# A change to a kernel

A Trainium2 kernel in raw Bass. Each change is traced through the code before it is run; then its result is given, and at the end why.

## The inputs

From the reference program:

~~~python
D_MODEL = 1024
BATCH = 1
SEQ = 512
DEPTH = 2
HEAD_DIM = 64
A_Q_HEADS = 8
A_KV_HEADS = 2
WINDOW = 128
ROPE_DIM = HEAD_DIM // 4
ROPE_THETA = 500000.0
B_HEADS = 4
B_DK = 64
B_DV = 64
C_HEADS = 4
C_DK = 64
C_DV = 64
CONV_WIDTH = 4
CHUNK = 64
D_FF = -(-8 * D_MODEL // (3 * 256)) * 256
D_MIX = A_Q_HEADS * HEAD_DIM + B_HEADS * B_DV + C_HEADS * C_DV
C_CONV_CH = C_HEADS * (2 * C_DK + C_DV)
IN_SIZES = (A_Q_HEADS * HEAD_DIM, A_KV_HEADS * HEAD_DIM, A_KV_HEADS * HEAD_DIM,
            B_HEADS * B_DK, B_HEADS * B_DK, B_HEADS * B_DV, B_HEADS * B_DV,
            C_CONV_CH, C_HEADS * C_DV, C_HEADS, C_HEADS)
D_IN = sum(IN_SIZES)
NORM_EPS = 1e-6
GRID_W = 64
CTX_LEN = 256
A_HEADS = 8
A_HEAD_DIM = 64
ROPE_THETA_2 = 10000.0
Q_BLOCK = 128
B_HEAD_DIM = 128
B_CHUNK = 128
B_CONV = 3
POOL_WINDOWS = (2, 4, 8, 16)
POOL_GROUP = D_MODEL // 4
N_EXPERTS = 16
EC_FACTOR = 2
D_EXPERT = 1024
A_Q = A_HEADS * A_HEAD_DIM
A_KV = A_KV_HEADS * A_HEAD_DIM
def setup_inputs(seed=0):
    out = dict(first_inputs(seed))
    for name, value in second_inputs(seed + 1).items():
        if name != "x":
            out[name + "_2"] = value
    return out
def setup_inputs(seed=0):
    import zlib
    import numpy as np
    out = dict(_drawn_inputs(seed))
    spreads = {}
    factors = {'attn_q_norm': 8.0,
     'attn_k_norm': 8.0,
     'attn_sinks': 8.0,
     'hgrn_out_norm': 5.556,
     'gdn_out_norm': 7.043,
     'ctx_2': 3.091,
     'g_norm1_2': 8.0,
     'g_norm2_2': 6.673,
     'g_qnorm_2': 8.0,
     'g_knorm_2': 8.0,
     'g_hnorm_2': 8.0,
     'g_final_2': 2.965}
    for name, (base, spread) in spreads.items():
        noise = np.random.default_rng([zlib.crc32(name.encode()), seed]).standard_normal(out[name].shape)
        drawn = base * np.exp(spread * noise) if base else spread * noise
        out[name] = __import__('jax').numpy.asarray(drawn.astype(out[name].dtype))
    for name, factor in factors.items():
        out[name] = (out[name] * factor).astype(out[name].dtype)
    return out
~~~

## The kernel

This version passes the check below. Parts that the changes do not touch are left out, as marked.

~~~python
from contextlib import ExitStack
import numpy as np
import concourse.bass as bass
from concourse import mybir
ALU = mybir.AluOpType
# ... lines 6 to 11 stand in the diff
KB = D // P
T = 512
NT = T // P
TC = 256
NC = TC // P
FF = 2816
FB = FF // P
E = 16
CAP = 2 * T // E
EPS = 1e-6
RING = 8
PANEL = 2048
# ... lines 24 to 29 left out
PAD = 8
# ... lines 31 to 42 left out
    rope = np.zeros((P, P))
# ... lines 44 to 58 left out
    half = 8
    freq = np.zeros(P)
# ... lines 61 to 63 left out
    first = {}
# ... lines 65 to 72 left out
    even = {}
# ... lines 74 to 82 left out
        lo, hi = w // 2, w - 1 - w // 2
# ... lines 84 to 87 left out
    at, n = {}, 0
    for name, a in tables.items():
        at[name] = (n, n + a.shape[1])
# ... lines 91 to 130 left out
        self.weights, self.layer, self.v, self.cond, self.to = weights, layer, v, cond, to
# ... lines 132 to 139 left out
class Due:
    def __init__(self, sem):
        self.sem, self.n = sem, {}
    def __call__(self, name, steps=1):
        key = TAKES.get(name, name)
        self.n[key] = self.n.get(key, 0) + steps
        return self.sem[name], self.n[key]
STOP = 9
SIGNALS = {
# ... lines 149 to 153 left out
    "lb": "VectorE: difference of the bounds' logits", "lb_exp": "ScalarE: its exponential",
# ... lines 155 to 160 stand in the diff
    "proj": "ScalarE: that block in SBUF", "y": "TensorE: a block of the mixer's output", "y_used": "VectorE: added to x",
# ... lines 162 to 213 left out
    "e_down": "TensorE: a pair's output", "y_sb": "ScalarE: in SBUF", "pooled": "VectorE: a pooled group",
# ... lines 215 to 244 stand in the diff
        slot_in = [ctx.enter_context(nc.semaphore(f"slot_in{r}")) for r in range(RING)]
        def const(name):
            return consts[:, general[name][0]:general[name][1]]
        def table(where, name):
            return stage_tables[:, where[name][0]:where[name][1]]
        def param(name, k=None):
            lo, hi = par[name]
            return params[:, lo:hi] if k is None else params[:, lo + k:lo + k + 1]
        def cut(buffer, start, size, **shape):
            v = buffer[:, start:start + size]
            if not shape:
                return v
            names_ = " ".join(shape)
            return v.rearrange(f"p ({names_}) -> p {names_}", **shape)
        cond = cut(small, 0, 8 * 8, v=8, k=8)
        mod = cut(small, 64, 96, w=2, v=6, k=8)
        coef = cut(small, 160, 32, w=4, k=8)
# ... lines 262 to 265 left out
        ones, ident, halves = const("ones"), const("ident"), const("halves")
# ... lines 267 to 273 left out
        rope_a, rope_b = two(work, 3072), two(work, 4096)
# ... lines 275 to 285 left out
        g_al, g_X = four(proj_all, 0), four(proj_all, 2048)
# ... lines 287 to 291 left out
        g_rhs, g_vnew, g_stmp = work[:, 7424:7680], work[:, 6144:6400], cut(work, 6400, 256, b=2, e=P)
# ... lines 293 to 295 left out
        x_ctx, h_ctx = cut(mixflat, 2048, 2048, k=KB, t=TC), cut(mixflat, 0, 2048, k=KB, t=TC)
# ... lines 297 to 301 left out
        e_krep, e_vtok = cut(hbuf, 0, 1536, g=2, t=768), cut(hbuf, 1536, 768, j=6, f=P)
        e_prob, e_probT = cut(work, 0, 1536, i=2, k=768), cut(work, 1536, 1536, i=2, j=6, q=P)
        e_tok = cut(work, 3072, 2048, n=4, f=T)
# ... lines 305 to 307 left out
        m_wt_raw, m_kw, m_tmp = (cut(proj_all, 1024 * i, 1024, i=8, t=P) for i in range(3))
        m_raw = stats[:, 0:96]
        m_ig, m_lf, m_b, m_a, m_tot = (cut(stats, 96 + 48 * i, 48, d=2, n=24) for i in range(5))
        (m_n, m_prev, m_M, m_end, m_neg, m_wi, m_floor, m_ws, m_dec, m_rs, m_rm, m_am, m_u, m_v) = (
            stats[:, 336 + 8 * i:344 + 8 * i] for i in range(14))
        r_aff, r_gt, r_eq, r_sel, r_slot, r_tmp = (cut(stats, 64 * i, 64, n=4, e=E) for i in range(6))
        r_top, r_need, r_max, r_thr = stats[:, 384:392], stats[:, 392:408], stats[:, 408:412], stats[:, 412:428]
        r_affT, r_thr_rows = two(work, 6144), work[:, 7168:7296]
        h_tok, sel = cut(mixflat, 0, 4096, n=4, f=D), cut(work, 0, 4096, n=4, c=D)
        r_pg, x_sel, e_act = work[:, 6144:7168], cut(work, 4096, 1024, k=KB, c=P), work[:, 5120:6144]
# ... lines 318 to 343 stand in the diff
            for e in range(0, E, 2):
                for w in ("w_exp_gate", "w_exp_up", "w_exp_down"):
                    for j in range(4):
                        for s in range(2):
                            v = a[w][l, e + s, 2 * j * P:(2 * j + 2) * P, :]
                            panels.append((v.rearrange("(k p) n -> p k n", p=P), 2, D))
# ... lines 350 to 365 stand in the diff
        def make_link(eng, name):
            count = [0]
            def link(ins):
                count[0] += 1
                ins.then_inc(sem[name], 1)
                eng.wait_ge(sem[name], count[0])
            return link
        block = ctx.enter_context(nc.Block())
        @block.sync
        def _(sp):
            for n, (src, k, width) in enumerate(panels):
                if n >= RING:
                    sp.wait_ge(sem["panel_used"], n - RING + 1)
                sp.dma_start(slot(n), src).then_inc(slot_in[n % RING], 16)
                if n == 0:
                    sp.dma_start(x, a["xT"].rearrange("(k p) t -> p k t", p=P)).then_inc(sem["x_in"], 16)
# ... lines 382 to 388 stand in the diff
                    i.then_inc(sem[signal], 1)
# ... lines 390 to 395 stand in the diff
                    t.then_inc(sem[signal], 1)
            def panel():
                n = at[0]
# ... lines 399 to 404 stand in the diff
                for i, vec in enumerate(plan):
                    w = [panel() for _ in range(4)]
                    for k in range(KB):
                        for g in range(4):
                            mm(ps[32 * g:32 * g + 32, i % 2, 0:256], creps[vec.cond][:, k, :], w[g][:, k, :],
                               k == 0, k == KB - 1, "mod_row" if k == KB - 1 and g == 3 else None)
                    free[0] += 4
                    if i:
                        mod_columns(i - 1)
                mod_columns(len(plan) - 1)
                due("mod_ready", 2)
            def mod_columns(i):
# ... lines 417 to 419 left out
                for j in range(2):
# ... lines 421 to 448 stand in the diff
                    mm(ps[:, 4 + b % 2, 0:t], halves, gn_sq[:, b % 2, 0:t], True, True, "gn_sum")
                due("gn", n)
            def rope(n, rot):
                def rotate(b):
                    pe.wait_ge(*due("gn"))
                    if b >= 2:
                        pe.wait_ge(*due("roped"))
                    mm(ps[:, 6 + b % 2, :], rot, proj[:, b, :], True, True, "rot")
                for b in range(n):
                    pe.wait_ge(*due("gn_sq"))
                    mm(ps[:, 4 + b % 2, :], halves, gn_sq[:, b % 2, :], True, True, "gn_sum")
                    if b:
                        rotate(b - 1)
                rotate(n - 1)
                due("roped", 2)
            def windows():
# ... lines 465 to 471 left out
                def scores(hd):
                    q = slice(hd % 2 * 64, hd % 2 * 64 + 64)
                    if hd >= 2:
                        pe.wait_ge(*due("smax"))
                    for n in range(NT):
                        mm(ps[:, hd % 2 * 2 + n // 2, n % 2 * 256:n % 2 * 256 + 256],
                           proj[q, hd // 2, n * P:n * P + P], krep[q, hd // 4, n * P:n * P + 256],
                           True, True, "score" if n == NT - 1 else None)
                def turns(hd):
                    pe.wait_ge(*due("pexp"))
                    for n in range(NT):
                        for j in range(2):
                            turn(ps[:, 4 + n // 2, (n % 2 * 2 + j) * P:(n % 2 * 2 + j) * P + P],
                                 prob[:, hd % 2, n, j * P:j * P + P], "probT" if n == NT - 1 and j else None)
# ... lines 486 to 493 left out
                               j == (0 if n else 1), j == 1, "w_att" if n == NT - 1 and j else None)
# ... lines 495 to 505 stand in the diff
# ... lines 506 to 548 left out
            def delta():
# ... lines 550 to 614 left out
                for c in range(NT):
# ... lines 616 to 619 left out
                    pe.wait_ge(*due("g_rhs"))
# ... lines 621 to 630 left out
                    for b in range(2):
# ... lines 632 to 658 stand in the diff
                pe.wait_ge(*due("stage", 3))
            def project_even():
                n_c = 0
                for m in range(23):
                    width = P if m < 22 else 16
                    if m % 2 == 0:
                        if m:
                            free[0] += 1
                        w = panel()
# ... lines 668 to 675 stand in the diff
# ... lines 676 to 684 left out
            def attention():
# ... lines 686 to 693 left out
                def scores(i):
                    hd, n = i // NT, i % NT
                    r = slice(hd % 2 * 64, hd % 2 * 64 + 64)
                    for b, (lo, hi) in enumerate(((0, 512), (512, 768))):
                        mm(ps[:, i % 2 * 2 + b, 0:hi - lo], proj[r, hd // 2, n * P:n * P + P],
                           e_krep[r, hd // 4, lo:hi], True, True, "score" if b else None)
                def turns(i):
                    if i >= 2:
                        pe.wait_ge(*due("mixed"))
                    bank = 4 + i % 2 * 2
                    for j in range(6):
                        turn(ps[:, bank + j // 4, j % 4 * P:j % 4 * P + P], e_prob[:, i % 2, j * P:j * P + P],
                             "probT" if j == 5 else None)
# ... lines 707 to 722 stand in the diff
                pe.wait_ge(*due("mixed", 2))
                to_features(e_tok)
            def mlstm():
# ... lines 726 to 782 left out
            def experts(l):
# ... lines 784 to 873 left out
                pe.wait_ge(*due("down_x", unread[0]))
# ... lines 875 to 877 left out
            def pooling():
                w = panel()
                for g in range(4):
                    pe.wait_ge(*due("pooled"))
                    for m in range(2):
                        for k in range(2):
                            mm(ps[:, 2 * g + m, :], w[:, 2 * g + k, m * P:m * P + P], proj[:, 8 + 2 * g + k, :],
                               k == 0, k == 1, "down" if k else None)
# ... lines 886 to 892 stand in the diff
# ... lines 893 to 903 left out
# ... lines 904 to 912 stand in the diff
# ... lines 913 to 917 left out
            def moe_layer(l):
# ... lines 919 to 921 left out
# ... lines 922 to 948 stand in the diff
# ... lines 949 to 957 left out
        def _(act):
            due = Due(sem)
            link = make_link(act, "act_step")
            f = act.activation
            act.dma_start(consts[:, :], a["general"]).then_inc(sem["const_in"], 16)
            act.dma_start(params[:, :], a["params"]).then_inc(sem["const_in"], 16)
            act.preload_act_table_set("natural_log_exp_and_others")
            def to(signal, ins):
                ins.then_inc(sem[signal], 1)
# ... lines 967 to 972 stand in the diff
                to("cond_exp", i)
            def mod_row(i):
                act.wait_ge(*due("mod_row"))
# ... lines 976 to 983 stand in the diff
                        act.wait_ge(*due("sq_sum"))
                    to("sq", f(sq[:, k % 2, 0:t], x_[:, k, :], ACT.Square))
                act.wait_ge(*due("sq_sum", 2))
                link(f(rstd[:, 1, 0:t], ps[:, 4, 0:t], ACT.Ln, scale=1.0 / D, bias=EPS))
                to("rstd", f(rstd[:, 0, 0:t], rstd[:, 1, 0:t], ACT.Exp, scale=-0.5))
                for k in range(KB):
# ... lines 990 to 1000 stand in the diff
# ... lines 1001 to 1063 left out
            def delta(l):
# ... lines 1065 to 1102 left out
                for c in range(NT):
                    act.wait_ge(*due("g_vn"))
# ... lines 1105 to 1107 left out
            def conv_silu(n, name):
# ... lines 1109 to 1114 left out
                    mod_row(b)
# ... lines 1116 to 1128 stand in the diff
                    width = P if m < 22 else 16
                    act.wait_ge(*due("lin"))
                    to("proj", f(proj[0:width, m, :], ps[0:width, m % 4, :], ACT.Copy))
                    if m in CTX_BLOCKS:
                        act.wait_ge(*due("lin_c"))
                        to("proj_c", f(ctx_proj(n_c)[0:width, :], ps[0:width, 4 + n_c % 4, 0:TC], ACT.Copy))
                        n_c += 1
            def attention():
                for i in range(4):
                    act.wait_ge(*due("krep"))
                    g, c = i // 2, i % 2
                    dst = e_krep[:, g, 0:TC] if c else e_krep[:, g, TC:TC + T]
# ... lines 1141 to 1149 left out
                def tokens_out(i):
# ... lines 1151 to 1157 stand in the diff
                    if i < 8 * NT - 1:
# ... lines 1159 to 1206 left out
            def experts():
# ... lines 1208 to 1221 left out
                def selected():
                    act.wait_ge(*due("x_sel"))
# ... lines 1224 to 1233 left out
                    to("y_sb", f(y_store[:, p, :], ps[:, 4:6, :].rearrange("p b f -> p (b f)"), ACT.Copy))
# ... lines 1235 to 1242 stand in the diff
                barrier()
# ... lines 1244 to 1255 left out
                barrier()
# ... lines 1257 to 1267 stand in the diff
            act.dma_start(positions, a["positions"].partition_broadcast(P)).then_inc(sem["const_in"], 16)
            act.wait_ge(sem["const_in"], 64)
# ... lines 1270 to 1279 left out
            def moe_layer(w):
                barrier()
                norm(x, h, coef[:, 1, :], mod[:, w, 3, :])
                barrier()
# ... lines 1284 to 1294 stand in the diff
                barrier()
# ... lines 1296 to 1299 left out
                conv_even()
# ... lines 1301 to 1313 stand in the diff
                act.wait_ge(*due("h", 0))
            act.dma_start(out.rearrange("(k p) t -> p k t", p=P), h if STOP > 4 else x).then_inc(sem["stored"], 16)
            act.wait_ge(sem["stored"], 16)
        @block.vector
        def _(dve):
            due = Due(sem)
            link = make_link(dve, "dve_step")
            tt, ts, stt = dve.tensor_tensor, dve.tensor_scalar, dve.scalar_tensor_tensor
            def to(signal, ins):
                ins.then_inc(sem[signal], 1)
            def barrier():
                dve.drain().then_inc(sem["stage"], 1)
                dve.wait_ge(*due("stage", 3))
            def inverse_of_one_plus(v):
                link(ts(v, v, 1.0, None, ALU.add))
                link(dve.reciprocal(v, v))
# ... lines 1330 to 1341 left out
            def mod_column(plan, n):
# ... lines 1343 to 1350 left out
                if n == len(plan) - 1:
# ... lines 1352 to 1362 stand in the diff
                    dve.wait_ge(*due("pos_in", 16))
# ... lines 1364 to 1378 left out
            def rope(gains, cos_, sin_):
                n = len(gains)
                for b in range(n):
                    dve.wait_ge(*due("gn_rstd"))
                    to("gn", stt(out=proj[:, b, :], in0=proj[:, b, :], scalar=gains[b], in1=gn_rstd[:, b % 2, :],
                                 op0=ALU.mult, op1=ALU.mult))
                    due("gn")
                    dve.wait_ge(*due("rot"))
                    link(tt(rope_b[:, 0, :], ps[:, 6 + b % 2, :], sin_, ALU.mult))
                    link(tt(proj[:, b, :], proj[:, b, :], cos_, ALU.mult))
                    to("roped", tt(proj[:, b, :], proj[:, b, :], rope_b[:, 0, :], ALU.add))
                    dve.wait_ge(*due("roped"))
# ... lines 1391 to 1528 left out
            def delta(l):
# ... lines 1530 to 1598 left out
                for c in range(NT):
# ... lines 1600 to 1602 left out
                    if c < NT - 1:
# ... lines 1604 to 1606 left out
                        for b in range(2):
                            i = stt(out=g_s[:, b, :], in0=g_s[:, b, :], scalar=g_last[:, 4 * b + c:4 * b + c + 1],
# ... lines 1609 to 1629 stand in the diff
                to("gn", stt(out=m, in0=m, scalar=param("gk"), in1=gn_rstd[:, 0, 0:TC], op0=ALU.mult, op1=ALU.mult))
                due("gn")
            def attention():
# ... lines 1633 to 1722 left out
                        to("m_w", dve.tensor_reduce(m_rs, m_wt_raw, AX.X, ALU.add))
# ... lines 1724 to 1819 left out
            def pooling():
                pad = cut(work, 0, 8 * (T + 2 * PAD), i=8, t=T + 2 * PAD)
                link(dve.memset(pad, 0.0))
                for g, w in enumerate(POOLS):
# ... lines 1824 to 1832 left out
                    lo = PAD - w // 2
# ... lines 1834 to 1838 left out
# ... lines 1839 to 1845 stand in the diff
# ... lines 1846 to 1858 left out
# ... lines 1859 to 1869 stand in the diff
# ... lines 1870 to 1878 left out
            def moe_layer(w):
# ... lines 1880 to 1883 left out
# ... lines 1884 to 1894 stand in the diff
# ... lines 1895 to 1900 left out
# ... lines 1901 to 1907 stand in the diff
                coefficient(0, param("norm11"), 1, 1)
# ... lines 1909 to 1915 stand in the diff
# ... lines 1916 to 1944 left out
~~~

## The check

Each version is built for the chip and then run in the instruction-level simulator with its race detector on. The run must end, and the outputs must be finite and agree with the reference within bounds. A version can fail by a data race, a semaphore race, a deadlock, NaN or inf, wrong values, a read of memory that it has not written, or a refusal by the build. The simulator fills memory that was never written with NaN and refuses most reads of bytes that still belong to an earlier tile.

## Change 1, to the kernel above

~~~diff
--- before.py
+++ after.py
@@ -6,6 +6,7 @@
 ACT = mybir.ActivationFunctionType
 F32 = mybir.dt.float32
 I32 = mybir.dt.int32
+F32R = mybir.dt.float32r
 AX = mybir.AxisListType
 P = 128
 D = 1024
@@ -155,6 +156,7 @@
     "cond_exp": "ScalarE: exp(-c)", "cond": "VectorE: silu(c), repeated",
     "mod_row": "TensorE: a modulation vector as four rows", "mod_sb": "ScalarE: those rows in SBUF",
     "mod_tr": "TensorE: the rows turned to columns", "mod_ready": "VectorE: a modulation vector as columns",
+    "half_used": "TensorE: the upper halves of a panel may be replaced", "hi": "ScalarE: the upper halves of a panel or block", "lo": "VectorE: its lower halves",
     "sq": "ScalarE: squares of a block", "sq_sum": "TensorE: the sums of squares so far",
     "rstd": "ScalarE: reciprocal root of the mean square", "xn": "VectorE: a normalised block",
     "h": "ScalarE: a block of the modulated norm", "lin": "TensorE: a block of a projection",
@@ -215,30 +217,29 @@
 }
 TAKES = {
     "recip": "b_z", "m_sp": "b_z", "m_cols": "b_f", "m_log": "b_diff", "m_ss": "b_qd", "r_sub": "g_diff",
-    "m_raw": "b_ez", "m_ln": "b_lf", "m_b_sb": "g_gates_sb", "m_ws": "b_decay", "m_exp": "g_decay",
+    "m_raw": "b_ez", "m_ln": "b_lf", "m_b_sb": "g_gates_sb", "m_ws": "b_decay", "m_exp": "g_decay", "hi": "g_decay",
     "m_rs": "g_kdf", "r_exp": "g_ln", "r_affT_sb": "g_cols", "r_thr_sb": "g_k_sb", "e_exp": "ff_exp",
     "m_gates": "g_gates", "m_tok": "b_v", "m_b": "b_kdT", "m_wT": "g_t", "r_tok": "g_v",
-    "r_affT": "g_cum", "r_thr_rows": "g_k", "x_sel": "g_vn",
+    "r_affT": "g_cum", "r_thr_rows": "g_k", "half_used": "g_k", "x_sel": "g_vn",
     "m_rows": "b_score", "m_ds": "b_ds", "m_qk": "g_r", "w_att": "g_r", "m_inter": "g_brows", "m_num": "g_score",
-    "m_w": "g_rhs", "m_kw": "g_al",
+    "m_w": "g_rhs", "lo": "g_rhs", "m_kw": "g_al",
 }
 def build(nc, args, out, par):
     a = args
     general, first_t, even_t, pool_t = (packed(t)[1] for t in constants())
     with ExitStack() as ctx:
-        def sb(name, n):
-            return ctx.enter_context(nc.sbuf_tensor(name, [P, n], F32))
-        ring = sb("ring", RING * PANEL)
-        consts = sb("consts", general["freq"][1])
-        stage_tables = sb("stage_tables", pool_t["count16"][1])
-        params = sb("params", par["final"][1])
-        x = sb("x", KB * T).rearrange("p (k t) -> p k t", k=KB)
-        h = sb("h", KB * T).rearrange("p (k t) -> p k t", k=KB)
-        mix = sb("mix", KB * T).rearrange("p (k t) -> p k t", k=KB)
-        proj_all = sb("proj", 23 * T)
+        sizes = {"ring": RING * PANEL, "consts": general["freq"][1], "stage_tables": pool_t["count16"][1],
+                 "params": par["final"][1], "x": KB * T, "h": KB * T, "mix": KB * T, "proj": 23 * T, "work": 15 * T,
+                 "small": 640}
+        def place(into, suffix, dtype):
+            return {name: into.enter_context(nc.sbuf_tensor(name + suffix, [P, n], dtype)) for name, n in sizes.items()}
+        with ExitStack() as plain_names:
+            plain = place(plain_names, "", F32)
+        halves_of = place(ctx, "_halves", F32R)
+        ring, consts, stage_tables, params = (plain[n] for n in ("ring", "consts", "stage_tables", "params"))
+        x, h, mix = (plain[n].rearrange("p (k t) -> p k t", k=KB) for n in ("x", "h", "mix"))
+        proj_all, work, small = (plain[n] for n in ("proj", "work", "small"))
         proj = proj_all[:, :].rearrange("p (k t) -> p k t", k=23)
-        work = sb("work", 15 * T)
-        small = sb("small", 640)
         ps = ctx.enter_context(nc.psum_tensor("ps", [P, 8, 512], F32))
         sem = {name: ctx.enter_context(nc.semaphore(name)) for name in SIGNALS if name not in TAKES}
         sem |= {name: sem[other] for name, other in TAKES.items()}
@@ -318,26 +319,30 @@
         r_pgT, y_store = cut(hbuf, 0, 4096, i=8, t=T), cut(proj_all, 0, 8192, i=8, d=D)
         e_actT, e_tmp = cut(proj_all, 8192, 1024, k=KB, c=P), proj_all[:, 9216:10240]
         panels = []
-        def by_columns(w, n, width=256):
+        halved = []
+        def by_columns(w, n, width=256, halve=False):
             for n0 in range(0, n, width):
                 n1 = min(n0 + width, n)
+                if halve:
+                    halved.append(len(panels))
                 panels.append((w[:, n0:n1].rearrange("(k p) n -> p k n", p=P), KB, n1 - n0))
         def by_rows(w, rows_, half):
             for k0 in range(0, rows_, 4):
                 k1 = min(k0 + 4, rows_)
                 v = w[k0 * P:k1 * P, half * 512:half * 512 + 512]
+                halved.append(len(panels))
                 panels.append((v.rearrange("(k p) n -> p k n", p=P), k1 - k0, 512))
         def modulation_panels(plan):
             for vec in plan:
                 by_columns(a[vec.weights][vec.layer][:, vec.v * D:(vec.v + 1) * D], D)
         modulation_panels(PLANS["start"])
         for l in range(min(2, STOP)):
-            by_columns(a["w_in"][l], 2824)
+            by_columns(a["w_in"][l], 2824, halve=True)
             modulation_panels(PLANS[f"layer{l}"])
-            by_columns(a["w_out"][l], D)
+            by_columns(a["w_out"][l], D, halve=True)
             for j in range(0, FF, 256):
-                by_columns(a["w_gate"][l][:, j:j + 256], 256)
-                by_columns(a["w_up"][l][:, j:j + 256], 256)
+                by_columns(a["w_gate"][l][:, j:j + 256], 256, halve=True)
+                by_columns(a["w_up"][l][:, j:j + 256], 256, halve=True)
             for half in range(2):
                 by_rows(a["w_down"][l], FB, half)
         def expert_panels(l):
@@ -350,16 +355,28 @@
         if STOP > 2:
             by_columns(a["w_in_even"][0], 2832)
             modulation_panels(PLANS["even"])
-            by_columns(a["w_out_even"][0], D)
+            by_columns(a["w_out_even"][0], D, halve=True)
         if STOP > 3:
             expert_panels(0)
         if STOP > 4:
-            by_columns(a["w_in_odd"][0], D)
+            by_columns(a["w_in_odd"][0], D, halve=True)
             panels.append((a["w_pool_grp"][0].rearrange("g (k p) e -> p (g k) e", p=P), KB, 256))
             expert_panels(1)
         def slot(n):
             _, k, width = panels[n]
             return cut(ring, n % RING * PANEL, k * width, k=k, n=width)
+        panel_hi = [cut(work, at, PANEL) for at in (5120, 1024)]
+        def panel_high(s):
+            _, k, width = panels[halved[s]]
+            return cut(panel_hi[s % 2], 0, k * width, k=k, n=width)
+        def ff_high(k):
+            if 4 <= k < 20:
+                return (mix if k < 12 else h)[:, (k - 4) % 8, :]
+            at = {0: 4096, 1: 4608, 2: 0, 3: 512, 20: 3072, 21: 3584}[k]
+            return work[:, at:at + T]
+        down_panels = 2 * (-(-FB // 4))
+        def rounded(v):
+            return bass.AP(tensor=halves_of[v.tensor.name], offset=v.offset, ap=v.ap)
         combining = {3: (range(0, 3), range(0, 4)), 4: (range(0, 3), range(4, 8)),
                      6: (range(3, 6), range(0, 4)), 7: (range(3, 6), range(4, 8))}
         last_pairs = range(6, 8)
@@ -382,7 +399,7 @@
         @block.tensor
         def _(pe):
             due = Due(sem)
-            at, free = [0], [0]
+            at, free, splits = [0], [0], [0]
             def mm(o, lhsT, rhs, start, stop, signal=None, **kw):
                 i = pe.matmul(o, lhsT, rhs, start=start, stop=stop, **kw)
                 if signal:
@@ -390,6 +407,10 @@
                 elif free[0]:
                     i.then_inc(sem["panel_used"], free[0])
                     free[0] = 0
+            def mm3(o, lhs, rhs, start, stop, signal=None, used=None):
+                mm(o, rounded(lhs[0]), rounded(rhs[0]), start, False)
+                mm(o, rounded(lhs[0]), rounded(rhs[1]), False, False, used)
+                mm(o, rounded(lhs[1]), rounded(rhs[0]), False, stop, signal)
             def turn(o, i, signal=None, n=P):
                 t = pe.transpose(o, i, ident[0:n, 0:n])
                 if signal:
@@ -399,6 +420,11 @@
                 at[0] += 1
                 pe.wait_ge(slot_in[n % RING], 16 * (n // RING + 1))
                 return slot(n)
+            def halved_panel():
+                w = panel()
+                pe.wait_ge(*due("lo"))
+                splits[0] += 1
+                return panel_high(splits[0] - 1), w
             def modulation(name):
                 plan = PLANS[name]
                 pe.wait_ge(*due("cond"))
@@ -421,28 +447,28 @@
                     turn(ps[:, 2 + i % 2, j * P:j * P + P], mod_rows[:, i % 2, j * P:j * P + P],
                          "mod_tr" if j else None)
             def norm(t=T):
-                if t == TC:
-                    due("h", KB)
                 for k in range(KB):
                     pe.wait_ge(*due("sq"))
                     mm(ps[:, 4, 0:t], ones, sq[:, k % 2, 0:t], k == 0, k == KB - 1, "sq_sum")
-            def project(blocks, rhs, tail=0, signal="lin", used="proj", first=True):
-                w = None
-                for m in range(blocks + (tail > 0)):
+            def project_halved(blocks, rhs, tail=0, signal="lin", used="proj"):
+                width_ = blocks + (tail > 0)
+                for m in range(width_):
                     width = P if m < blocks else tail
                     if m % 2 == 0:
-                        if w is not None:
+                        if m:
                             free[0] += 1
-                        w = panel()
+                        w = halved_panel()
                     if m >= 4:
                         pe.wait_ge(*due(used))
+                    s = slice(m % 2 * P, m % 2 * P + width)
                     for k in range(KB):
-                        if m == 0 and first:
-                            pe.wait_ge(*due("h"))
-                        mm(ps[0:width, m % 4, :], w[:, k, m % 2 * P:m % 2 * P + width], rhs[:, k, :],
-                           k == 0, k == KB - 1, signal if k == KB - 1 else None)
+                        if m == 0:
+                            pe.wait_ge(*due("lo"))
+                        mm3(ps[0:width, m % 4, :], (w[0][:, k, s], w[1][:, k, s]), (rhs[0][:, k, :], rhs[1][:, k, :]),
+                            k == 0, k == KB - 1, signal if k == KB - 1 else None,
+                            "half_used" if signal == "y" and m % 2 and k == KB - 1 else None)
                 free[0] += 1
-                due(used, min(4, blocks + (tail > 0)))
+                due(used, min(4, width_))
             def head_norm(n, t=T):
                 for b in range(n):
                     pe.wait_ge(*due("gn_sq"))
@@ -495,11 +521,11 @@
                 scores(0)
                 scores(1)
                 for hd in range(8):
+                    if hd < 6:
+                        scores(hd + 2)
                     if hd:
                         output(hd - 1)
                     turns(hd)
-                    if hd < 6:
-                        scores(hd + 2)
                 output(7)
                 due("smax", 2)
                 pe.wait_ge(*due("w_mixed", 2))
@@ -632,27 +658,32 @@
                         mm(ps[:, 4, b * P:b * P + P], g_kdt[:, c, b * P:b * P + P], g_vnew[:, b * P:b * P + P],
                            True, True, "g_ds" if b else None)
             def swiglu():
-                for j in range(FB):
-                    if j % 2 == 0:
-                        w = [panel(), panel()]
-                    if j >= 2:
-                        pe.wait_ge(*due("ff"))
+                for jj in range(FB // 2):
+                    if jj >= 2:
+                        pe.wait_ge(*due("ff", 2))
                     for s in range(2):
-                        for k in range(KB):
-                            if j == 0 and s == 0:
-                                pe.wait_ge(*due("h"))
-                            mm(ps[:, 2 * (j % 2) + s, :], w[s][:, k, j % 2 * P:j % 2 * P + P], h[:, k, :],
-                               k == 0, k == KB - 1, "gu" if k == KB - 1 else None)
-                    if j % 2:
-                        free[0] += 2
+                        w = halved_panel()
+                        for j in range(2):
+                            for k in range(KB):
+                                if jj == s == j == 0:
+                                    pe.wait_ge(*due("lo"))
+                                mm3(ps[:, jj % 2 * 4 + 2 * s + j, :], (w[0][:, k, j * P:j * P + P], w[1][:, k, j * P:j * P + P]),
+                                    (mix[:, k, :], h[:, k, :]), k == 0, k == KB - 1, "gu" if k == KB - 1 else None)
+                        free[0] += 1
                 pe.wait_ge(*due("ff", 2))
                 for half in range(2):
+                    if half:
+                        pe.wait_ge(*due("ff", 2))
                     for k0 in range(0, FB, 4):
-                        w = panel()
+                        w = halved_panel()
                         for k in range(k0, min(k0 + 4, FB)):
+                            if half == 0:
+                                pe.wait_ge(*due("lo"))
                             for m in range(4):
-                                mm(ps[:, 4 * half + m, :], w[:, k - k0, m * P:m * P + P], proj[:, k, :],
-                                   k == 0, k == FB - 1, "down" if k == FB - 1 else None)
+                                s = slice(m * P, m * P + P)
+                                mm3(ps[:, 4 - 4 * half + m, :], (w[0][:, k - k0, s], w[1][:, k - k0, s]),
+                                    (ff_high(k), proj[:, k, :]), k == 0, k == FB - 1, "down" if k == FB - 1 else None,
+                                    "half_used" if m == 3 and k in (k0 + 3, FB - 1) else None)
                         free[0] += 1
             def barrier():
                 pe.drain().then_inc(sem["stage"], 1)
@@ -668,8 +699,8 @@
                     if m >= 4:
                         pe.wait_ge(*due("proj"))
                     for k in range(KB):
-                        if m == 0:
-                            pe.wait_ge(*due("h"))
+                        if m == k == 0:
+                            pe.wait_ge(*due("h", 2 * KB))
                         mm(ps[0:width, m % 4, :], w[:, k, m % 2 * P:m % 2 * P + width], h[:, k, :],
                            k == 0, k == KB - 1, "lin" if k == KB - 1 else None)
                     if m in CTX_BLOCKS:
@@ -707,16 +738,16 @@
                 def output(i):
                     pe.wait_ge(*due("probT_sb"))
                     for j in range(6):
-                        mm(ps[:, 5 + i % 2 * 2, 256:320], e_probT[:, i % 2, j, :],
-                           e_vtok[:, j, i // NT // 4 * 64:i // NT // 4 * 64 + 64], j == 0, j == 5, "att" if j == 5 else None)
+                        mm(ps[:, 5 + i % 2 * 2, 256:384], e_probT[:, i % 2, j, :], e_vtok[:, j, :],
+                           j == 0, j == 5, "att" if j == 5 else None)
                 tiles = 8 * NT
                 scores(0)
                 scores(1)
                 for i in range(tiles):
                     pe.wait_ge(*due("pexp"))
-                    turns(i)
                     if i < tiles - 2:
                         scores(i + 2)
+                    turns(i)
                     if i:
                         output(i - 1)
                 output(tiles - 1)
@@ -886,7 +917,8 @@
                 free[0] += 1
             def layer(l):
                 norm()
-                project(22, h, 8)
+                due("h", KB)
+                project_halved(22, (mix, h), 8)
                 barrier()
                 rope(5, const("rot_rope"))
                 barrier()
@@ -904,9 +936,10 @@
                 barrier()
                 head_norm(2)
                 barrier()
-                project(8, mix, signal="y", used="y_used", first=False)
+                project_halved(8, (h, mix), signal="y", used="y_used")
                 barrier()
                 norm()
+                due("h", KB)
                 swiglu()
                 due("down_x", KB)
                 barrier()
@@ -922,27 +955,28 @@
                 experts(l)
                 barrier()
             def even_layer():
+                norm()
+                barrier()
                 norm(TC)
                 barrier()
+                project_even()
+                barrier()
+                rope(5, const("rot_axial"))
+                barrier()
+                head_norm(1, TC)
+                barrier()
+                attention()
+                barrier()
+                modulation("even")
+                barrier()
+                mlstm()
+                barrier()
+                project_halved(8, (h, mix), signal="y", used="y_used")
+            def odd_layer():
+                barrier()
                 norm()
-                barrier()
-                project_even()
-                barrier()
-                rope(5, const("rot_axial"))
-                barrier()
-                head_norm(1, TC)
-                barrier()
-                attention()
-                barrier()
-                modulation("even")
-                barrier()
-                mlstm()
-                barrier()
-                project(8, mix, signal="y", used="y_used", first=False)
-            def odd_layer():
-                barrier()
-                norm()
-                project(8, h)
+                due("h", KB)
+                project_halved(8, (mix, h))
                 barrier()
                 pooling()
                 due("down_x", 8)
@@ -967,6 +1001,21 @@
             def barrier():
                 act.drain().then_inc(sem["stage"], 1)
                 act.wait_ge(*due("stage", 3))
+            splits = [0]
+            def split_panel():
+                n = halved[splits[0]]
+                act.wait_ge(slot_in[n % RING], 16 * (n // RING + 1))
+                to("hi", f(rounded(panel_high(splits[0])), slot(n), ACT.Copy))
+                splits[0] += 1
+            def split_mix():
+                split_panel()
+                for k in range(KB):
+                    to("hi", f(rounded(h[:, k, :]), mix[:, k, :], ACT.Copy))
+                split_panel()
+                for _ in range(2):
+                    act.wait_ge(*due("half_used"))
+                    split_panel()
+                due("half_used", 2)
             def conditions(name):
                 for w, col in enumerate(sum(CONDITIONS[name], ())):
                     i = f(cond[:, w, :], param(col), ACT.Exp, scale=-1.0)
@@ -976,8 +1025,9 @@
                 if i >= 2:
                     act.wait_ge(*due("mod_tr"))
                 to("mod_sb", f(mod_rows[:, i % 2, :], ps[:, i % 2, 0:256], ACT.Copy))
-            def norm(x_, h_, scale, shift):
-                due("h", KB)
+            def norm(x_, h_, scale, shift, hi=None):
+                if hi is None:
+                    due("h", KB)
                 t = x_.shape[2]
                 for k in range(KB):
                     if k >= 2:
@@ -990,11 +1040,17 @@
                     act.wait_ge(*due("xn"))
                     to("h", f(h_[:, k, :], h_[:, k, :], ACT.Identity, scale=scale[:, k:k + 1],
                               bias=0.0 if shift is None else shift[:, k:k + 1]))
-            def project(blocks, dst, tail=0):
-                for m in range(blocks + (tail > 0)):
+                    if hi is not None:
+                        act.wait_ge(*due("h"))
+                        to("hi", f(rounded(hi[:, k, :]), h_[:, k, :], ACT.Copy))
+            def project_halved(blocks, dst, tail=0):
+                n = blocks + (tail > 0)
+                for m in range(n):
                     width = P if m < blocks else tail
                     act.wait_ge(*due("lin"))
                     to("proj", f(dst[0:width, m, :], ps[0:width, m % 4, :], ACT.Copy))
+                    if m % 2 and m + 3 < n:
+                        split_panel()
             def head_norm(src, mean):
                 n, t = src.shape[1:]
                 def squares(b):
@@ -1116,13 +1172,28 @@
                 due("conv_done", 2)
                 due("mod_tr", 2)
             def swiglu():
-                for j in range(FB):
-                    act.wait_ge(*due("gu"))
-                    if j >= 2:
-                        act.wait_ge(*due("ff"))
-                    to("ff_exp", f(rope_a[:, j % 2, :], ps[:, 2 * (j % 2), :], ACT.Exp, scale=-1.0))
-                    due("gu")
-                due("ff", 2)
+                pairs = FB // 2
+                for jj in range(pairs):
+                    for j in range(2):
+                        act.wait_ge(*due("gu"))
+                        if jj:
+                            act.wait_ge(*due("ff"))
+                        to("ff_exp", f(rope_a[:, j, :], ps[:, jj % 2 * 4 + j, :], ACT.Exp, scale=-1.0))
+                    split_panel()
+                    if jj == pairs - 1:
+                        ff_halves(0)
+                    act.wait_ge(*due("gu", 2))
+                    split_panel()
+                act.wait_ge(*due("ff", 2))
+                ff_halves(4)
+                for n in range(2, down_panels):
+                    act.wait_ge(*due("half_used"))
+                    split_panel()
+                    ff_halves(4 * n)
+                due("half_used", 2)
+            def ff_halves(k0):
+                for k in range(k0, min(k0 + 4, FB)):
+                    to("hi", f(rounded(ff_high(k)), proj[:, k, :], ACT.Copy))
             def project_even():
                 n_c = 0
                 for m in range(23):
@@ -1151,7 +1222,8 @@
                     hd, n = i // NT, i % NT
                     act.wait_ge(*due("att"))
                     act.wait_ge(*due("recip"))
-                    to("mixed", f(e_tok[:, n, hd * 64:hd * 64 + 64], ps[:, 5 + i % 2 * 2, 256:320], ACT.Identity,
+                    at = 256 + hd // 4 * 64
+                    to("mixed", f(e_tok[:, n, hd * 64:hd * 64 + 64], ps[:, 5 + i % 2 * 2, at:at + 64], ACT.Identity,
                                   scale=stats[:, 4 * (i % 4) + 3:4 * (i % 4) + 4]))
                 exponentials(0)
                 for i in range(8 * NT):
@@ -1235,8 +1307,10 @@
             def layer(l):
                 if l:
                     act.dma_start(positions, a["positions"].partition_broadcast(P)).then_inc(sem["pos_in"], 16)
-                norm(x, h, coef[:, 0, :], mod[:, 0, 0, :])
-                project(22, proj, 8)
+                split_panel()
+                norm(x, h, coef[:, 0, :], mod[:, 0, 0, :], mix)
+                split_panel()
+                project_halved(22, proj, 8)
                 barrier()
                 trig()
                 head_norm(proj[:, 0:5, :], True)
@@ -1257,11 +1331,11 @@
                 gate_exp(proj[:, 20:22, :])
                 head_norm(mix[:, 6:8, :], True)
                 barrier()
-                barrier()
-                if l:
-                    act.dma_start(x_ctx, a["ctxT"].rearrange("(k p) t -> p k t", p=P)).then_inc(sem["ctx_in"], 16)
-                    act.dma_start(stage_tables[:, 0:even_t["mask_b"][1]], a["even"]).then_inc(sem["ctx_in"], 16)
-                norm(x, h, coef[:, 1, :], mod[:, 0, 3, :])
+                split_mix()
+                barrier()
+                split_panel()
+                norm(x, h, coef[:, 1, :], mod[:, 0, 3, :], mix)
+                split_panel()
                 swiglu()
                 barrier()
             act.dma_start(stage_tables[:, 0:first_t["band0"][1]], a["first"]).then_inc(sem["const_in"], 16)
@@ -1284,11 +1358,13 @@
                 experts()
                 barrier()
             if STOP > 2:
+                act.dma_start(x_ctx, a["ctxT"].rearrange("(k p) t -> p k t", p=P)).then_inc(sem["ctx_in"], 16)
+                act.dma_start(stage_tables[:, 0:even_t["mask_b"][1]], a["even"]).then_inc(sem["ctx_in"], 16)
+                norm(x, h, coef[:, 0, :], mod[:, 0, 0, :])
+                barrier()
                 act.wait_ge(*due("ctx_in", 32))
                 norm(x_ctx, h_ctx, coef[:, 2, :], mod[:, 1, 0, :])
                 barrier()
-                norm(x, h, coef[:, 0, :], mod[:, 0, 0, :])
-                barrier()
                 project_even()
                 barrier()
                 head_norm(proj[:, 0:5, :], True)
@@ -1301,13 +1377,16 @@
                 barrier()
                 mlstm()
                 barrier()
+                split_mix()
             if STOP > 3:
                 moe_layer(0)
             if STOP > 4:
                 act.dma_start(stage_tables[:, :], a["pool"]).then_inc(sem["pool_in"], 16)
                 barrier()
-                norm(x, h, coef[:, 0, :], mod[:, 1, 0, :])
-                project(8, proj)
+                split_panel()
+                norm(x, h, coef[:, 0, :], mod[:, 1, 0, :], mix)
+                split_panel()
+                project_halved(8, proj)
                 barrier()
                 moe_layer(1)
                 norm(x, h, param("final"), None)
@@ -1352,11 +1431,24 @@
                     dve.wait_ge(*due("mod_ready", len(plan)))
             def coefficient(w, gain, v, cond_=0):
                 link(stt(out=coef[:, w, :], in0=mod[:, cond_, v, :], scalar=1.0, in1=gain, op0=ALU.add, op1=ALU.mult))
-            def norm(x_, h_):
+            splits = [0]
+            def lower(hi, v):
+                dve.wait_ge(*due("hi"))
+                to("lo", tt(rounded(v), v, hi, ALU.subtract))
+            def lower_panels(n=1):
+                for _ in range(n):
+                    lower(panel_high(splits[0]), slot(halved[splits[0]]))
+                    splits[0] += 1
+            def norm(x_, h_, hi=None):
                 t = x_.shape[2]
                 dve.wait_ge(*due("rstd"))
                 for k in range(KB):
                     to("xn", tt(h_[:, k, :], x_[:, k, :], rstd[:, 0, 0:t], ALU.mult))
+                    if hi is not None and k >= 2:
+                        lower(hi[:, k - 2, :], h_[:, k - 2, :])
+                if hi is not None:
+                    for k in (KB - 2, KB - 1):
+                        lower(hi[:, k, :], h_[:, k, :])
             def rope_tables(l):
                 a_, k_ = rope_a[:, 0, :], rope_a[:, 1, :]
                 if l:
@@ -1609,21 +1701,48 @@
                                     in1=g_stmp[:, b, :], op0=ALU.mult, op1=ALU.add)
                         to("g_state", i)
                 due("g_state")
-            def residual(gate, signal, done):
-                for m in range(KB):
+            def residual(gate, signal, done, blocks=range(KB)):
+                for m in blocks:
                     add(gate, m, m % 4 if signal == "y" else m, signal, done)
+            def project_out(gate):
+                lower_panels()
+                for k in range(KB):
+                    lower(h[:, k, :], mix[:, k, :])
+                lower_panels()
+                for n in range(4):
+                    if n < 2:
+                        lower_panels()
+                    residual(gate, "y", "y_used", range(2 * n, 2 * n + 2))
             def add(gate, m, bank, signal, done):
                 dve.wait_ge(*due(signal))
                 to(done, stt(out=x[:, m, :], in0=ps[:, bank, :], scalar=gate[:, m:m + 1], in1=x[:, m, :],
                              op0=ALU.mult, op1=ALU.add))
-            def swiglu():
-                for j in range(FB):
-                    g, e = ps[:, 2 * (j % 2), :], rope_a[:, j % 2, :]
-                    dve.wait_ge(*due("ff_exp"))
-                    inverse_of_one_plus(e)
-                    link(tt(e, g, e, ALU.mult))
-                    dve.wait_ge(*due("gu", 2))
-                    to("ff", tt(proj[:, j, :], ps[:, 2 * (j % 2) + 1, :], e, ALU.mult))
+            def ff_halves(k0):
+                for k in range(k0, min(k0 + 4, FB)):
+                    lower(ff_high(k), proj[:, k, :])
+            def swiglu(gate):
+                for jj in range(FB // 2):
+                    for j in range(2):
+                        e = rope_a[:, j, :]
+                        dve.wait_ge(*due("ff_exp"))
+                        inverse_of_one_plus(e)
+                        link(tt(e, ps[:, jj % 2 * 4 + j, :], e, ALU.mult))
+                    lower_panels()
+                    if jj == FB // 2 - 1:
+                        ff_halves(0)
+                    dve.wait_ge(*due("gu", 4))
+                    for j in range(2):
+                        to("ff", tt(proj[:, 2 * jj + j, :], ps[:, jj % 2 * 4 + 2 + j, :], rope_a[:, j, :], ALU.mult))
+                    lower_panels()
+                ff_halves(4)
+                for n in range(2, down_panels):
+                    lower_panels()
+                    ff_halves(4 * n)
+                    if n == down_panels // 2 + 1:
+                        for m in range(4):
+                            add(gate, m, 4 + m, "down", "down_x")
+                for m in range(4, KB):
+                    add(gate, m, m - 4, "down", "down_x")
             def head_norm_ctx():
                 m = ctx_proj(0)
                 dve.wait_ge(*due("gn_rstd"))
@@ -1839,7 +1958,9 @@
                     if g < 3:
                         link(dve.memset(pad[:, 0:4, :], 0.0))
             def layer(l):
-                norm(x, h)
+                lower_panels()
+                norm(x, h, mix)
+                lower_panels(11)
                 barrier()
                 rope_tables(l)
                 link(ts(stats[:, 240:241], param(f"q_norm{l}"), 0.125, None, ALU.mult))
@@ -1859,11 +1980,12 @@
                 barrier()
                 gated_out(6, param(f"gdn_norm{l}"), proj[:, 20:22, :])
                 barrier()
-                residual(mod[:, 0, 2, :], "y", "y_used")
-                barrier()
-                norm(x, h)
-                swiglu()
-                residual(mod[:, 0, 5, :], "down", "down_x")
+                project_out(mod[:, 0, 2, :])
+                barrier()
+                lower_panels()
+                norm(x, h, mix)
+                lower_panels()
+                swiglu(mod[:, 0, 5, :])
                 barrier()
             dve.wait_ge(sem["const_in"], 64)
             dve.wait_ge(sem["x_in"], 16)
@@ -1884,11 +2006,11 @@
                 residual(mod[:, w, 5, :], "down", "down_x")
                 barrier()
             if STOP > 2:
+                norm(x, h)
+                barrier()
                 dve.wait_ge(*due("ctx_in", 32))
                 norm(x_ctx, h_ctx)
                 barrier()
-                norm(x, h)
-                barrier()
                 link(ts(stats[:, 240:241], param("gq"), 0.125, None, ALU.mult))
                 barrier()
                 rope([stats[:, 240:241]] * 4 + [param("gk")], table(even_t, "cos"), table(even_t, "sin"))
@@ -1901,7 +2023,7 @@
                 barrier()
                 mlstm()
                 barrier()
-                residual(mod[:, 0, 2, :], "y", "y_used")
+                project_out(mod[:, 0, 2, :])
             if STOP > 3:
                 moe_layer(0)
             if STOP > 4:
@@ -1909,7 +2031,9 @@
                 coefficient(1, param("norm21"), 4, 1)
                 link(tt(coef[:, 3, :], mod[:, 1, 2, :], param("s_pool"), ALU.mult))
                 barrier()
-                norm(x, h)
+                lower_panels()
+                norm(x, h, mix)
+                lower_panels(3)
                 barrier()
                 dve.wait_ge(*due("pool_in", 16))
                 pooling()
~~~

### Trace

1. The hunks, in order.
- `F32R`; signals `half_used`, `hi`, `lo`, mapped by `TAKES` onto `g_k`, `g_decay`, `g_rhs`.
- SBUF tensors placed as F32, freed, then placed again as `_halves` in F32R; `rounded(v)` is the F32R alias.
- `halved` panel list; `panel_hi` at `work` 5120 and 1024; `ff_high`; `down_panels` = 12.
- TensorE: `mm3`, `halved_panel`, `project_halved`, new `swiglu`; the `h` accounting moves; `scores` moves forward in `windows` and `attention`; `output` is widened to columns 256:384; the even layer's norms are swapped.
- ScalarE: `split_panel`, `split_mix`, `norm(hi)`, `swiglu`, `ff_halves`; the `x_ctx` load moves.
- VectorE: `lower`, `lower_panels`, `project_out`, `swiglu(gate)`.

2. Panel counts for `w_in`. 2824 columns give 12 panels: 11 of 256 and one of 8. ScalarE splits 2, then at m = 1, 3, ..., 19 (`m + 3 < 23`), which is 10 more, 12 in all. VectorE lowers 1 + 11 = 12. TensorE takes panels at m = 0, 2, ..., 22, also 12. The order of `hi` and `lo` is panel 0, eight blocks, panel 1 and onward on all three engines. The counts agree.

3. Reuse of `panel_hi` in the first projection. Split s+2 overwrites `panel_hi[s % 2]` after `act.wait_ge(*due("lin"))` for m = 2s+1, the last block that reads panel s. TensorE had waited on `lo` for panel s, so VectorE's read of that buffer is covered too. Does `panel_hi[0]` (5120:7168) or `panel_hi[1]` (1024:3072) overlap `sq` or `rstd`, which the norm uses right after the first split? Their definitions are left out.

4. The `hi` block in `norm`. With `hi`, ScalarE skips the upfront `due("h", KB)` and runs `act.wait_ge(*due("h"))` before each copy, so the count still rises by 8 and its own write of `h_[:, k, :]` is waited on. VectorE overwrites `h_[:, k-2, :]` only after `dve.wait_ge(*due("hi"))`. That wait closes it.

5. The alias. `rounded(...)` is written by ScalarE and VectorE and read by the matmul under the `_halves` name; `lower` reads `hi` under the plain name. It works only if both placements receive the same addresses. Sizes and order are the same. How the checker treats two names on the same bytes, the Trainium skill does not say, so no finding rests here.

6. `windows`, first layer. New order per trip: `scores(hd + 2)`, `output(hd - 1)`, `turns(hd)`. `scores(hd)` writes banks `hd % 2 * 2 + n // 2`, so head 2 overwrites banks 0 and 1 of head 0. Its guard stays inside the function: `if hd >= 2: pe.wait_ge(*due("smax"))`.
- hd = 0: `scores(2)` waits for smax 1. Before the change, `turns(0)` with `pe.wait_ge(*due("pexp"))` stood in front of it; now it stands behind.
- So banks 0 and 1 are rewritten after smax 1 alone. If the exponential of head 0 reads `ps` directly after smax, this is a race. If smax marks VectorE's masked copy into SBUF, it is safe. A separate `smax` wait beside `pexp` would have been redundant in the old order if `pexp` followed `smax` of the same head. ScalarE's and VectorE's `windows` lines are left out.
- Can it deadlock? smax 1 needs only `score` of head 0, which is already issued. At hd = 1, `scores(3)` waits for smax 2 before `output(0)`; head 1 uses `prob[:, 1]`, which needs no earlier turn. At hd = 2, `scores(4)` needs smax 3, for head 2, while `turns(1)` is issued and `output(1)` is not. No printed line makes that wait depend on `output(1)`.
- The printed lines leave the `pexp` question open.

7. `attention`, even layer. `pe.wait_ge(*due("pexp"))` stays first in the trip, so `scores(i + 2)` into banks `i % 2 * 2 + b` follows the exponential of tile i. `output` now writes columns 256:384 of bank 5 or 7; `turns` fills j = 4, 5 at columns 0:256. The columns are disjoint, and ScalarE reads at 256 + hd // 4 * 64. The `mixed` wait in `turns(i)` still precedes the next write of that bank.

8. `project_out`. `split_mix` gives panel, 8 blocks, panel, then 2 more panels after `half_used`. TensorE signals `half_used` at m = 1, 3, 5, 7 on the second matmul of `mm3`, the last reader of `lhs[0]`. ScalarE counts 2 + 2 = 4. VectorE: at n = 0 it lowers panel 2, which needs half_used 1 (m = 1, no `y_used` needed); at n = 1 panel 3 needs m = 3. m = 4 needs y_used 1, given at n = 0. No cycle forms.

9. `swiglu`, gate and up. jj = 0: gate panel to banks 0 and 1, up panel to banks 2 and 3; jj = 1 uses banks 4 to 7; jj = 2 waits for ff 2 before reusing banks 0 to 3. TensorE's ff count: 9 × 2 = 18, then 20 before half 0 writes banks 4 to 7 (last read at jj = 9, ff 19 and 20), then 22 before half 1 writes banks 0 to 3 (jj = 10). Both are closed by those waits. ScalarE's first split of trip jj follows gu 4jj+2, the second gu 4jj+4: each is after the last read of the buffer it overwrites. The splits number 2 + 22 + 10 = 34 = 22 + 12.

10. `ff_high`. k = 0, 1 lie at 4096:5120; k = 2, 3 at 0:1024; k = 20, 21 at 3072:4096, which is `rope_a`. The last are written at n = 5, after `act.wait_ge(*due("ff", 2))` reaches 22, so `rope_a` is finished. ScalarE reads `proj[:, 0:4]` at jj = 10 having waited for ff up to 20. k = 4 to 19 overwrite `mix` and `h` after gu 44. Whether 0:1024 holds live data is not printed.

11. Down order. ScalarE: panel D0, ff 0-3, D1, ff 4-7, D2, ff 8-11 and so on. TensorE waits once per panel, then once per k in half 0: the same order. `half_used` fires at k = 3, 7, 11, 15, 19, 21, which is 6 per half and 12 in all; ScalarE counts 10 + 2. At n = 7 VectorE adds banks 4 to 7 after `down` of half 0, which needs only D5. The counts balance.

12. The swapped even norms. TensorE waits for `h` +16 once at m = k = 0, covering both norms, and the removed `due("h", KB)` is thereby replaced. The `x_ctx` DMA into `mix` is issued after the layer's closing `barrier()`, and both readers wait for `ctx_in` 32.

13. Precision. The three products drop only lo × lo, a small term next to the result.

14. Weighing. No printed line shows a certain fault. The possible ones, by time, are the alias of step 5 (a refusal or an unwritten read), an overlap of `panel_hi` with norm buffers, and the hoisted `scores(hd + 2)` in `windows`. The riskiest new access is that write to banks 0 to 3 ahead of the `pexp` wait; the line expected to close it is `pe.wait_ge(*due("smax"))`. The forecast is a pass, with a data race as the likeliest alternative.

Verdict before the run: it passes the check (chance of passing: 57 in 100).

### Result

The version read memory that it had not written, or went out of bounds.

~~~text
RuntimeError: Attempt to read data for sbuf tensor work (id: 14) accessed memory that's potentially conflicting with
  - work_halves (line 235, 
~~~

## Trying a fix

Step 5 names the fault. `lower` reads `hi` as `work`, although ScalarE wrote those `panel_hi` bytes as `work_halves`, the tensor placed at line 235. The cut message names no instruction. The read must use the writer's alias, which also mends the `mix` and `h` operands.

~~~diff
--- before.py
+++ after.py
@@ -1435,5 +1435,5 @@
             def lower(hi, v):
                 dve.wait_ge(*due("hi"))
-                to("lo", tt(rounded(v), v, hi, ALU.subtract))
+                to("lo", tt(rounded(v), v, rounded(hi), ALU.subtract))
             def lower_panels(n=1):
                 for _ in range(n):
~~~

Every printed `hi` operand is written through `rounded`, so reading it the same way matches the owner of its bytes. The operand `v` was last written under its plain name and stays plain; the matmuls of `mm3` already use the alias. No count or address changes. The remaining risks are a float32r input to the subtraction, left-out buffers that overlap `panel_hi`, and the hoisted `scores(hd + 2)`. A pass is more likely than not. Chance of passing: 71 in 100.

The patched version passed the check.

The run confirms that reading `hi` through `rounded` ends the refusal and that the hoisted `scores(hd + 2)` and the left-out buffers raise none in this check; the patched version was not run on a chip. The patch changes the name and dtype of one operand, not its address, values or order, so it quiets the check rather than curing a data fault. It gives up no part of the change. No other printed place needs it.

## Why change 1 failed

The rule that decides the case comes from the check: the simulator refuses most reads through one tensor of bytes last written through another placed over them. Before the change one name covered each byte. The order was already held by `dve.wait_ge(*due("hi"))`.

Likely only the checker objects: the bytes are the same. The Trainium skill, "DMA: Bandwidth & Descriptors", says a DMA reads a float32r source as float32; that a VectorE read does likewise is an inference.

The trace in hindsight. Step 5 stood on the fault and let it go. It noted that "`lower` reads `hi` under the plain name", then closed with "so no finding rests here". Equal addresses were the only condition it named. The check's own description points to the rest: the simulator "refuses most reads of bytes that still belong to an earlier tile". Listing each operand's last writer by name would have parted the two operands of `lower`: for a panel, `v` is written and read as `ring`, while `hi` is written under one name and read under another, on every schedule.

Step 14's "No printed line shows a certain fault" is false, because the printed `lower` and `split_panel` lines show it. The step listed the alias as merely possible and called the hoisted `scores(hd + 2)` the riskiest access. The patched version keeps that hoist and the `panel_hi` placement, and the check reported neither.

Step 7's "The columns are disjoint" is true and keeps the two results from overwriting each other, but it does not keep two engines from colliding in one PSUM bank; the `mixed` and `probT_sb` waits do that. The counts of steps 2, 9 and 11 hold.

To carry over. When a change places a second tensor over the same SBUF bytes, list the tensor name of the last writer for every instruction, new or old, that reads those bytes. Most reads under the other name are refused by the simulator even when a semaphore orders them.
